# A change to a kernel

A Trainium2 kernel in Tile for eight cores. Each change is traced through the code before it is run; then its result is given, and at the end why.

## The inputs

From the reference program:

~~~python
D_MODEL = 1024
BATCH = 1
SEQ = 1024
DEPTH = 2
N_MIXERS = 2
D_TOK = 3 * D_MODEL // 4
D_MEM = D_MODEL - D_TOK
HG_EXPAND = 128
HG_HEADS = D_TOK // HG_EXPAND
HG_VDIM = D_TOK // HG_HEADS
HG_CHUNK = 64
GM_CHUNK = 128
GM_GROUPS = 6
GM_GDIM = D_TOK // GM_GROUPS
MEM_LEN = 256
MEM_HEADS = 4
MEM_HDIM = D_MEM // MEM_HEADS
D_FF = -(-8 * D_MODEL // (3 * 256)) * 256
N_A = (DEPTH + 1) // 2
N_B = DEPTH // 2
EPS = 1e-6
kernel_name = "hybrid_hgrn2_gmlp_memxattn"
_first_inputs = setup_float32
_narrow_inputs = setup_float32
~~~

The reference program's inputs, by name, type and shape, before any split over the cores:

~~~text
x: bfloat16 [1, 1024, 1024]
mem: bfloat16 [1, 256, 1024]
mix_norm: bfloat16 [2, 1024]
mem_norm: bfloat16 [2, 1024]
w_mem_kv: bfloat16 [2, 1024, 512]
w_out: bfloat16 [2, 1024, 1024]
hg_w_in: bfloat16 [1, 1024, 3328]
hg_lb: bfloat16 [3, 768]
hg_onorm: bfloat16 [1, 768]
gm_w_in: bfloat16 [1, 1024, 1792]
gm_ln_g: bfloat16 [1, 768]
gm_ln_b: bfloat16 [1, 768]
gm_ws: bfloat16 [1, 6, 128, 128]
gm_bs: bfloat16 [1, 6, 128]
ffn_norm: bfloat16 [2, 1024]
w_ffn_in: bfloat16 [2, 1024, 5632]
w_ffn_out: bfloat16 [2, 2816, 1024]
final_norm: bfloat16 [1024]
~~~

## The kernel

This version passes the check below.

~~~python
import numpy as np
import concourse.bass as bass
import concourse.tile as tile
from concourse import mybir
from concourse.replica_groups import get_cc_xor_peer_info
from concourse.libnrt import logical_to_physical_core_id, PhysicalAddress, get_dma_mask_from_physical
BF = mybir.dt.bfloat16
F32 = mybir.dt.float32
H16 = mybir.dt.float16
U16 = mybir.dt.uint16
ACTF = mybir.ActivationFunctionType
ALU = mybir.AluOpType
AX = mybir.AxisListType
P = 128
D = 1024
KO = 8
NB = 2
T = 256
HPC = 3
DT = 384
FF = 2816
FH = 1408
NFT = 11
EPS = 1e-6
CHUNKS = [(0, 3), (3, 3), (6, 3), (9, 2)]
def input_shard_spec():
    return {
        "x": (None, ("core_a", "core_b"), None),
        "w_ffn_out": (None, "hbm", None),
    }
def _tables():
    tab = np.zeros((8, 20), np.float32)
    for r in range(8):
        j = r // 2
        for i in range(4):
            for m in range(4):
                tab[r, i * 4 + m] = 1.0 if i < m < j else 0.0
            tab[r, 16 + i] = 0.0 if i < j else -1.0e4
    cst = np.zeros((P, 128 + 32), np.float32)
    cst[:, 0:128] = np.eye(P)
    return tab, cst
def _peer(arm, rank):
    base = arm.logical - arm.logical % 8
    phys = logical_to_physical_core_id(base + rank, arm.node_id_4)
    pa = PhysicalAddress.from_phys(phys, node_id=arm.node_id_4)
    return dict(pid=pa.pnc, routing_id=pa.rid, dma_engine_mask=get_dma_mask_from_physical(arm.pa.phys, phys))
def kernel(tc, ins, outs):
    nc = tc.nc
    PSUM = bass.MemoryType.PSUM
    pools = [
        tc.tile_pool(name="cst", bufs=1),
        tc.tile_pool(name="wts", bufs=1),
        tc.tile_pool(name="act", bufs=1),
        tc.tile_pool(name="wrk", bufs=2),
        tc.tile_pool(name="ps", bufs=1, space=PSUM),
    ]
    from contextlib import ExitStack
    with ExitStack() as es:
        cst, wts, act, wrk, ps = [es.enter_context(p) for p in pools]
        _body(tc, nc, ins, outs, cst, wts, act, wrk, ps)
def _body(tc, nc, ins, outs, cst, wts, act, wrk, ps):
    V, S, PE, G, SY = nc.vector, nc.scalar, nc.tensor, nc.gpsimd, nc.sync
    tab_np, _ = _tables()
    tab = nc.inline_tensor(tab_np, name="grp_tab")
    STW = 3 * 128 + 6
    st_s = act.tile([P, STW], BF, name="st_s")
    st_r = act.tile([P, 4, STW], BF, name="st_r")
    px = [act.tile([P, D], BF, name=f"px{b}") for b in range(NB)]
    rx = [[act.tile([P, D], BF, name=f"rx{e}{b}") for b in range(NB)] for e in range(2)]
    rx = rx + rx
    ls_s = [act.tile([P, 2], F32, name=f"ls_s{b}") for b in range(NB)]
    ls_r = [act.tile([P, 2], F32, name=f"ls_r{b}") for b in range(NB)]
    gat = [act.tile([P, 3, D], BF, name=f"gat{b}") for b in range(NB)]
    ones = cst.tile([P, 256], BF, name="ones")
    V.memset(ones[:], 1.0)
    ident32 = cst.tile([P, P], F32, name="ident32")
    V.memset(ident32[:], 0.0)
    tri = cst.tile([P, P], F32, name="tri")
    V.memset(tri[:], 1.0)
    rows = cst.tile([48, P], BF, name="rows")
    for n_, name in enumerate(("mix_norm", "ffn_norm", "mem_norm")):
        G.dma_start(out=rows[16 * n_:16 * n_ + 16, :], in_=ins[name][:, :].rearrange("l (k p) -> (l k) p", p=P))
    G.affine_select(out=ident32[:], in_=ident32[:], compare_op=ALU.not_equal, fill=1.0, base=0,
                    pattern=[[-1, P]], channel_multiplier=1)
    G.affine_select(out=tri[:], in_=tri[:], compare_op=ALU.is_ge, fill=0.0, base=0,
                    pattern=[[1, P]], channel_multiplier=-1)
    mhalf = cst.tile([P, 4], F32, name="mhalf")
    V.memset(mhalf[:], -0.5)
    gv = [gat[b][:].rearrange("p a b -> p (a b)").bitcast(F32) for b in range(NB)]
    V.memset(gv[0], 0.0)
    ident = cst.tile([P, P], BF, name="ident")
    ident16 = cst.tile([P, P], H16, name="ident16")
    V.tensor_copy(ident[:], ident32[:])
    V.tensor_copy(ident16[:], ident32[:])
    G.memset(st_r[:].rearrange("p a b -> p (a b)").bitcast(F32), 0.0)
    V.memset(gv[1][:, 0:840], 0.0)
    G.memset(gv[1][:, 840:1536], 0.0)
    shared = [st_r[:], ls_r[0][:], ls_r[1][:], gat[0][:], gat[1][:]] + [rx[e][b][:] for e in range(2) for b in range(NB)]
    with tc.collective(replica_groups=[list(range(8))], shared_outs=shared, sems=31) as cc:
        ET = mybir.EngineType
        with tc.manual_schedule(engines={ET.PE, ET.Activation, ET.DVE, ET.Pool, ET.SP}):
            _main(tc, nc, ins, outs, cst, wts, act, wrk, ps, cc, tab,
                  st_s, st_r, px, rx, ls_s, ls_r, gat, ident32, tri, ones, rows, ident, ident16, mhalf)
def _main(tc, nc, ins, outs, cst, wts, act, wrk, ps, cc, tab, st_s, st_r, px, rx, ls_s, ls_r, gat, ident32, tri, ones, rows, ident, ident16, mhalf):
    V, S, PE, G, SY = nc.vector, nc.scalar, nc.tensor, nc.gpsimd, nc.sync
    POOL = mybir.EngineType.Pool
    sem_st, sem_g = cc.sems[0], [[cc.sems[11], cc.sems[12]], [cc.sems[29], cc.sems[30]]]
    sem_ls = [cc.sems[1], cc.sems[2]]
    sem_x = [[[cc.sems[[3, 13, 21][p] + 2 * e + b] for p in range(3)] for b in range(NB)] for e in range(4)]
    def bank(tag, dt=F32, name=None):
        n = 512 if dt == F32 else 1024
        return ps.tile([P, n], dt, tag=tag, bufs={"mm": 3, "acc": 3, "tr": 1, "wu": 1}[tag], name=name or tag)
    xb = [act.tile([P, D], BF, tag=f"xf{b}", name=f"xb{b}") for b in range(NB)]
    SY.dma_start(out=xb[0][:], in_=ins["x"][0, 0:P, :])
    S.dma_start(out=xb[1][:], in_=ins["x"][0, P:2 * P, :])
    S.preload_act_table_set("natural_log_exp_and_others")
    pid = SY.snap(SY.partition_id())
    h = SY.snap(pid % 2)
    h384 = SY.snap(h * DT)
    h128 = SY.snap(h * P)
    h1408 = SY.snap(h * FH)
    w0 = ins["hg_w_in"][0]
    w1 = ins["gm_w_in"][0]
    dmas = []
    def wdma(out, in_):
        d = SY.dma_start(out=out, in_=in_)
        if len(dmas) >= 6:
            tc.add_manual_dep(d.ins, dmas[-6].ins.name,
                              mybir.DependencyInfo(mybir.DependencyClass.Sync, mybir.DependencyReason.DATA), reason="few in flight")
        dmas.append(d)
    def ko(ap):
        return ap.rearrange("(o p) n -> p o n", p=P)
    def slot(name):
        return wts.tile([P, KO * DT], BF, tag="wch", bufs=13, name=name)
    def cols_load(name, parts):
        t = slot(name)
        v = t[:].rearrange("p (o n) -> p o n", o=KO)
        for c, n, src in parts:
            m = 4 if n > P else 2
            for q in range(m):
                o = slice(q * KO // m, (q + 1) * KO // m)
                wdma(v[:, o, c:c + n], ko(src)[:, o, :])
        return v
    row4 = cst.tile([4, DT], BF, name="row4")
    SY.dma_start(out=row4[0:3, :], in_=ins["hg_lb"][:, bass.ds(h384, DT)])
    SY.dma_start(out=row4[3:4, :], in_=ins["hg_onorm"][0:1, bass.ds(h384, DT)])
    wf = cols_load("wf", [(0, DT, w0[:, bass.ds(h384 + 768, DT)])])
    memb = [act.tile([P, D], BF, tag="xbn", bufs=2, name=f"memb{b}") for b in range(2)]
    for b in range(2):
        SY.dma_start(out=memb[b][:], in_=ins["mem"][0, b * P:(b + 1) * P, :])
    wv = cols_load("wv", [(0, DT, w0[:, bass.ds(h384 + 1536, DT)])])
    wq = cols_load("wq", [(0, DT, w0[:, bass.ds(h384, DT)])])
    wm = []
    for l in range(2):
        qsrc = [(0, P, w0[:, bass.ds(h128 + 3072, P)])] if l == 0 else []
        wm.append(cols_load(f"wm{l}", qsrc + [(P, P, ins["w_mem_kv"][l][:, bass.ds(h128, P)]),
                                       (2 * P, P, ins["w_mem_kv"][l][:, bass.ds(h128 + 256, P)])]))
    wg = cols_load("wg", [(0, DT, w0[:, bass.ds(h384 + 2304, DT)])])
    tabt = cst.tile([P, 20], F32, name="tabt")
    SY.dma_start(out=tabt[:], in_=tab[bass.ds(pid, 1), :].broadcast_to([P, 20]))
    def load_wo(l):
        w = slot(f"wo{l}")
        v = w[:].rearrange("p (k n) -> p k n", k=3)
        m = wts.tile([P, D], BF, tag="wom", bufs=2, name=f"wom{l}")
        src = ins["w_out"][l, bass.ds(h384, DT), :].rearrange("(k p) n -> p k n", p=P)
        for k in range(3):
            wdma(v[:, k, :], src[:, k, :])
        wdma(m[:], ins["w_out"][l, bass.ds(h128 + 768, P), :])
        return lambda k, c: v[:, k, c] if k < 3 else m[:, c]
    def load_ffi(l):
        r = []
        for (c0, n) in CHUNKS:
            r.append([cols_load(f"ffi{l}{c0}{gu}", [(0, n * P, ins["w_ffn_in"][l][:, bass.ds(h1408 + (gu * FF + c0 * P), n * P)])])
                      for gu in range(2)])
        return r
    def load_ffo(l):
        r = []
        for (c0, n) in CHUNKS:
            v = slot(f"ffo{l}{c0}")[:].rearrange("p (k n) -> p k n", k=3)
            for k in range(n):
                wdma(v[:, k, :], ins["w_ffn_out"][l, (c0 + k) * P:(c0 + k + 1) * P, :])
            r.append(v)
        return r
    wo0 = load_wo(0)
    lng = cst.tile([P, 2, DT], BF, name="lng")
    SY.dma_start(out=lng[:, 0, :], in_=ins["gm_ln_g"][0:1, bass.ds(h384, DT)].broadcast_to([P, DT]))
    SY.dma_start(out=lng[:, 1, :], in_=ins["gm_ln_b"][0:1, bass.ds(h384, DT)].broadcast_to([P, DT]))
    h3 = SY.snap(h * 3)
    wsr = cst.tile([P, HPC, P], BF, name="wsr")
    SY.dma_start(out=wsr[:], in_=ins["gm_ws"][0, bass.ds(h3, 3), :, :].rearrange("g t s -> t g s"))
    bsr = cst.tile([1, DT], BF, name="bsr")
    SY.dma_start(out=bsr[:], in_=ins["gm_bs"][0:1, bass.ds(h3, 3), :].rearrange("o g t -> o (g t)"))
    gfin = cst.tile([P, D], BF, name="gfin")
    SY.dma_start(out=gfin[:], in_=ins["final_norm"][0:D].unsqueeze(0).broadcast_to([P, D]))
    ffi0 = load_ffi(0)
    ffo0 = load_ffo(0)
    wv1 = cols_load("wv1", [(0, DT, w1[:, bass.ds(h384 + 768, DT)])])
    wqm1 = wts.tile([P, KO, P], BF, tag="wom", bufs=2, name="wqm1")
    wdma(wqm1[:], ko(w1[:, bass.ds(h128 + 1536, P)]))
    wu1 = cols_load("wu1", [(0, DT, w1[:, bass.ds(h384, DT)])])
    wo1 = load_wo(1)
    ffi1 = load_ffi(1)
    ffo1 = load_ffo(1)
    def rsqrt(out, in_, eps, scale=1.0):
        t = wrk.tile([P, 4], F32, tag="rsq", bufs=4, name="rsq")
        n = in_.shape[-1]
        V.tensor_scalar(t[:, 0:n], in_, scale, eps, ALU.mult, ALU.add)
        G.tensor_tensor(out, t[:, 0:n], mhalf[:, 0:n], ALU.pow)
    def n_sq(xt):
        ss = wrk.tile([P, 1], F32, tag="ss", bufs=3, name="ss")
        junk = wrk.tile([P, D], BF, tag="junk", bufs=1, name="junk")
        S.activation(junk[:], xt, ACTF.Square, accum_out=ss[:])
        return ss
    def n_rs(ss):
        r = wrk.tile([P, 1], F32, tag="rstd", bufs=4, name="rstd")
        rsqrt(r[:], ss[:], EPS, 1.0 / D)
        return r
    def n_xn(xt, r, out=None):
        xn = out if out is not None else wrk.tile([P, D], H16, tag="xn", bufs=2, name="xn")[:]
        V.tensor_scalar(xn, xt, r[:], None, ALU.mult)
        return xn
    def t_half(xn, half, tag="mm"):
        pt = bank(tag)
        for k in range(4):
            kk = half * 4 + k
            PE.matmul(pt[:, k * P:(k + 1) * P], lhsT=xn[:, kk * P:(kk + 1) * P], rhs=ident16[:], start=True, stop=True)
        return pt
    def t_evac(pt, half, g, out):
        V.tensor_tensor(out[:, half * 4:half * 4 + 4, :], pt[:].rearrange("p (k t) -> p k t", k=4),
                        g[:, half * 4:half * 4 + 4].unsqueeze(2).to_broadcast([P, 4, P]), ALU.mult)
    def norm_T(xn, g, out):
        for half in range(2):
            t_evac(t_half(xn, half), half, g, out)
    def hT_tile(b, name):
        return act.tile([P, KO, P], H16, tag=f"hT{b}", name=name)
    def mm_k(out, w, c0, n, rhs):
        for k in range(KO):
            PE.matmul(out, lhsT=w[:, k, c0:c0 + n], rhs=rhs[:, k, :], start=(k == 0), stop=(k == KO - 1))
    def send_pair(dst, src, sem, wait=2200):
        for arm in tc.SwitchCoreId([POOL], n=128):
            cc.remote_dma(dst, src, remote_sem=sem, **_peer(arm, (arm.logical % 8) ^ 1))
        cc.wait_inc(sem, 16, acquire=[dst], expected_ns=wait)
    wbank = bank("wu")
    def warm(n):
        for _ in range(n):
            PE.matmul(wbank[:, 0:256], lhsT=ones[:, 0:P], rhs=ones[:, 0:256], start=True, stop=True)
    warm(22)
    ss = [n_sq(xb[b][:]) for b in range(NB)]
    rA = n_rs(ss[0])
    xnA = n_xn(xb[0][:], rA)
    rB = n_rs(ss[1])
    rps = bank("tr", BF)
    PE.transpose(rps[:, 0:48], rows[:], ident[0:48, 0:48])
    cols = cst.tile([P, 48], F32, name="cols")
    V.tensor_copy(cols[:], rps[:, 0:48])
    gmix = [cols[:, 0:8], cols[:, 8:16]]
    gffn = [cols[:, 16:24], cols[:, 24:32]]
    gmem = [cols[:, 32:40], cols[:, 40:48]]
    hT = [hT_tile(b, f"hT0{b}") for b in range(NB)]
    pts = [t_half(xnA, 0), t_half(xnA, 1)]
    t_evac(pts[0], 0, gmix[0], hT[0])
    xnB = n_xn(xb[1][:], rB)
    t_evac(pts[1], 1, gmix[0], hT[0])
    r4 = bank("tr", BF)
    for k in range(3):
        PE.transpose(r4[:, 4 * k:4 * k + 4], row4[:, k * P:(k + 1) * P], ident[0:4, 0:4])
    pts = [t_half(xnB, 0), t_half(xnB, 1)]
    c4 = cst.tile([P, 4, 3], F32, name="c4")
    V.tensor_copy(c4[:], r4[:, 0:12].rearrange("p (k d) -> p d k", d=4))
    hl = c4[:, 0:3, :]
    onrm = c4[:, 3, :]
    lbt = cst.tile([P, 6, 3], F32, name="lbt")
    mx = lbt[:, 0, :]
    V.tensor_tensor(mx, hl[:, 0, :], hl[:, 1, :], ALU.max)
    V.tensor_tensor(mx, mx, hl[:, 2, :], ALU.max)
    V.tensor_tensor(lbt[:, 1:4, :], hl, lbt[:, 0:1, :].to_broadcast([P, 3, 3]), ALU.subtract)
    S.activation(lbt[:, 1:4, :], lbt[:, 1:4, :], ACTF.Exp)
    S.preload_act_table_set("sigmoid_and_others")
    for half in range(2):
        t_evac(pts[half], half, gmix[0], hT[1])
    def proj_T(w, b):
        t = bank("acc")
        for i in range(HPC):
            mm_k(t[:, i * P:(i + 1) * P], w, i * P, P, hT[b])
        return t[:, 0:DT].rearrange("p (h t) -> p h t", h=HPC)
    mbig = cst.tile([P, 32], F32, name="mbig")
    mdia = cst.tile([P, 32], F32, name="mdia")
    s16 = cst.tile([P, 1], F32, name="s16")
    n16 = cst.tile([P, 1], F32, name="n16")
    mdu = cst.tile([P, 32], mybir.dt.int32, name="mdu")
    for b4 in range(4):
        G.tensor_copy(mdia[32 * b4:32 * b4 + 32, :], tri[32 * b4:32 * b4 + 32, 32 * b4:32 * b4 + 32])
    G.memset(mbig[:], 0.0)
    V.reduce_sum(s16[:], ident32[:].rearrange("p (a b c) -> p a b c", a=4, b=2)[:, :, 0, :], axis=AX.XY)
    V.tensor_scalar(n16[:], s16[:], -1.0, 1.0, ALU.mult, ALU.add)
    G.tensor_copy(mbig[:, 16:32], s16[:].to_broadcast([P, 16]))
    G.tensor_scalar(mdia[:, 16:32], mdia[:, 16:32], n16[:], None, ALU.mult)
    V.tensor_copy(mdu[:], mdia[:])
    scT = act.tile([P, NB, HPC, P], BF, name="scT")
    G.memset(scT[:].rearrange("p b h t -> p (b h t)").bitcast(F32), 0.0)
    kM = [act.tile([P, 2, 256], H16, name=f"kM{l}") for l in range(2)]
    for l in range(2):
        G.memset(kM[l][:].rearrange("p a b -> p (a b)").bitcast(F32), 0.0)
    def n_sq_v(xt):
        ss = wrk.tile([P, 1], F32, tag="ss", bufs=3, name="ssv")
        junk = wrk.tile([P, D], BF, tag="junk", bufs=1, name="junk")
        V.tensor_tensor_reduce(junk[:], xt, xt, 1.0, 0.0, ALU.mult, ALU.add, ss[:])
        return ss
    sg = act.tile([P, D], F32, tag="xr0", name="sg")[:, 0:768].rearrange("p (h t) -> p h t", h=HPC)
    fps = [proj_T(wf, b) for b in range(NB)]
    S.activation(sg[:, :, 0:P], fps[0], ACTF.Sigmoid)
    ss1 = n_sq(memb[1][:])
    S.activation(sg[:, :, P:2 * P], fps[1], ACTF.Sigmoid)
    S.preload_act_table_set("natural_log_exp_and_others")
    ssm = [n_sq_v(memb[0][:])]
    V.tensor_tensor(lbt[:, 4, :], lbt[:, 1, :], lbt[:, 2, :], ALU.add)
    V.tensor_tensor(lbt[:, 4, :], lbt[:, 4, :], lbt[:, 3, :], ALU.add)
    V.reciprocal(lbt[:, 4, :], lbt[:, 4, :])
    lb = cst.tile([P, 3, 3], F32, name="lb")
    V.tensor_tensor(lbt[:, 5, :], lbt[:, 1, :], lbt[:, 4, :], ALU.mult)
    V.tensor_scalar(lb[:, 0, :], lbt[:, 5, :], 1e-18, None, ALU.max)
    V.tensor_scalar(lb[:, 1, :], lbt[:, 5, :], -1.0, None, ALU.add)
    V.tensor_scalar(lb[:, 2, :], lbt[:, 5, :], -1.0, 1.0, ALU.mult, ALU.add)
    def mem_T_mm(k):
        pt = bank("mm")
        for u in range(2):
            for b in range(2):
                PE.matmul(pt[:, u * 256 + b * P:u * 256 + (b + 1) * P], lhsT=xm[b][:, (k + u) * P:(k + u + 1) * P], rhs=ident16[:], start=True, stop=True)
        return pt
    def mem_T_evac(l, mT, k, pt):
        for u in range(2):
            if l and u:
                V.tensor_scalar(mT[:, k + u, :], pt[:, u * 256:u * 256 + 256], gmem[l][:, k + u:k + u + 1], None, ALU.mult)
                continue
            S.activation(mT[:, k + u, :], pt[:, u * 256:u * 256 + 256], ACTF.Copy, scale=gmem[l][:, k + u:k + u + 1])
    mT0 = act.tile([P, KO, 256], H16, tag="m1", name="mT0")
    lf = [act.tile([P, DT], F32, tag=f"vg{i}", name=f"lf{i}")[:, 0:T] for i in range(2)]
    lf.append(wrk.tile([P, DT], F32, tag="sq", bufs=2, name="lf2")[:, 0:T])
    kT = act.tile([P, HPC, T], BF, tag="kT", name="kT")
    bb = act.tile([P, D], F32, tag="xr1", name="bb")[:, 0:768].rearrange("p (h t) -> p h t", h=HPC)
    for i in range(HPC):
        S.activation(lf[i], sg[:, i, :], ACTF.Ln, scale=lb[:, 2, i:i + 1], bias=lb[:, 0, i:i + 1])
        G.tensor_scalar(kT[:, i, :], sg[:, i, :], -1.0, lb[:, 1, i:i + 1], ALU.add, ALU.mult)
    ssm.append(ss1)
    rm = [n_rs(ssm[b]) for b in range(2)]
    xmt = act.tile([P, 2, D], H16, tag="m0", name="xm")
    xm = [xmt[:, b, :] for b in range(2)]
    vt = act.tile([P, NB, DT], BF, name="vt")
    def tok_proj(out, w, hTb):
        for k in range(KO):
            PE.matmul(out, lhsT=hTb[:, k, :], rhs=w[:, k, :], start=(k == 0), stop=(k == KO - 1))
    pvs = [bank("acc"), bank("acc")]
    for b in range(NB):
        tok_proj(pvs[b][:, 0:DT], wv, hT[b])
    qT = act.tile([P, HPC, T], BF, name="qT")
    pqs = [proj_T(wq, b) for b in range(2)]
    ek = act.tile([P, HPC, T], BF, tag="x32", name="ek")
    kst = act.tile([P, HPC, T], BF, tag="x16", name="kst")
    def e_kst(i):
        V.tensor_tensor(kst[:, i, :], ek[:, i, :], kT[:, i, :], ALU.mult)
    kps = [bank("mm", BF), bank("tr", BF)]
    ktk = act.tile([P, HPC, NB, P], BF, tag="kb", name="ktk")
    def state_T(i):
        t, o = kps[i // 2], (i % 2) * 256
        for b in range(NB):
            PE.transpose(t[:, o + b * P:o + (b + 1) * P], kst[:, i, b * P:(b + 1) * P], ident[:])
    for i in range(HPC):
        for b in range(NB):
            c = slice(b * P, (b + 1) * P)
            V.tensor_tensor_scan(bb[:, i, c], ones[:, 0:P], lf[i][:, c], 0.0, ALU.mult, ALU.add)
        b2 = bb[:, i, :].rearrange("p (n t) -> p n t", t=P)
        V.tensor_tensor(lf[i].rearrange("p (n t) -> p n t", t=P), b2[:, :, P - 1:P].to_broadcast([P, 2, P]), b2, ALU.subtract)
        if i < 2:
            S.activation(vt[:, i, :], pvs[i][:, 0:DT], ACTF.Copy)
        S.activation(ek[:, i, :], lf[i], ACTF.Exp)
        if i:
            e_kst(i - 1)
            state_T(i - 1)
        if i == 1:
            S.activation(qT[:, :, 0:P], pqs[0], ACTF.Copy)
    dec = act.tile([P, HPC, NB], F32, name="dec")
    blast = bb[:].rearrange("p h (b t) -> p h b t", b=NB)[:, :, :, P - 1]
    ltot = act.tile([P, HPC], F32, name="ltot")
    V.tensor_scalar(xm[0], memb[0][:], rm[0][:], None, ALU.mult)
    e_kst(2)
    S.activation(dec[:], blast, ACTF.Exp)
    S.activation(qT[:, :, P:2 * P], pqs[1], ACTF.Copy)
    V.tensor_copy(ktk[:, 0:2].rearrange("p h b k -> p (h b k)"), kps[0][:, 0:512])
    state_T(2)
    def blk(t, b, u):
        return t[:, :, b * P:(b + 1) * P].rearrange("p h (n two u) -> p h n two u", two=2, u=u)
    def blk1(t, u):
        return t[:, :, :].rearrange("p h (n two u) -> p h n two u", two=2, u=u)
    def lvl_sub(hh, b):
        n = 64 // hh
        d = wrk.tile([P, HPC, P], F32, tag="dd", bufs=6, name=f"d{hh}")
        bv, dv = blk(bb, b, hh), blk1(d, hh)
        ref = bv[:, :, :, 0, hh - 1:hh].to_broadcast([P, HPC, n, hh])
        G.tensor_tensor(dv[:, :, :, 0, :], ref, bv[:, :, :, 0, :], ALU.subtract)
        G.tensor_tensor(dv[:, :, :, 1, :], bv[:, :, :, 1, :], ref, ALU.subtract)
        return d
    def mid_sub(b):
        d = wrk.tile([P, HPC, P], F32, tag="dd", bufs=6, name="db")
        b48 = bb[:, :, b * P:(b + 1) * P].rearrange("p h (n t) -> p h n t", t=16)
        G.tensor_tensor(d[:].rearrange("p h (n t) -> p h n t", t=16), b48, b48[:, :, :, 7:8].to_broadcast([P, HPC, 8, 16]), ALU.subtract)
        return d
    def lvl_exp(d, scale=1.0, e=None):
        e = wrk.tile([P, HPC, P], BF, tag="ee", bufs=4, name="e") if e is None else e
        S.activation(e[:], d, ACTF.Exp, scale=scale)
        return e
    xs = {hh: act.tile([P, HPC, T], BF, tag=f"x{hh}", name=f"x{hh}") for hh in (64, 32)}
    def lvl_mul(hh, b, e):
        ev, ov, kv, qv_ = blk1(e, hh), blk(xs[hh], b, hh), blk(kT, b, hh), blk(qT, b, hh)
        V.tensor_tensor(ov[:, :, :, 0, :], ev[:, :, :, 0, :], kv[:, :, :, 0, :], ALU.mult)
        V.tensor_tensor(ov[:, :, :, 1, :], ev[:, :, :, 1, :], qv_[:, :, :, 1, :], ALU.mult)
    d64 = lvl_sub(64, 0)
    V.tensor_copy(ktk[:, 2].rearrange("p b k -> p (b k)"), kps[1][:, 0:256])
    V.tensor_tensor(ltot[:], blast[:, :, 0], blast[:, :, 1], ALU.add)
    V.tensor_copy(st_s[:, 384:387], ltot[:])
    V.tensor_tensor(st_s[:, 387:390], ltot[:], st_s[:, 384:387], ALU.subtract)
    SA = act.tile([P, HPC, P], BF, name="SA")
    Sps = [bank("acc") for _ in range(3)]
    def state_mm(i, b):
        o = Sps[b][:, i * P:(i + 1) * P] if i < 2 else Sps[2][:, b * P:(b + 1) * P]
        PE.matmul(o, lhsT=ktk[:, i, b, :], rhs=vt[:, b, i * P:(i + 1) * P], start=True, stop=True)
        return o
    so = {(i, b): state_mm(i, b) for b in range(NB) for i in range(2)}
    for b in range(NB):
        so[2, b] = state_mm(2, b)
    pq = bank("tr")
    mm_k(pq[:, 0:P], wm[0], 0, P, hT[0])
    mm_k(pq[:, P:2 * P], wm[0], 0, P, hT[1])
    e64 = lvl_exp(d64[:])
    S.activation(SA[:, 0:2, :], Sps[0][:, 0:256].rearrange("p (h v) -> p h v", h=2), ACTF.Copy)
    S.activation(SA[:, 2, :], Sps[2][:, 0:P], ACTF.Copy)
    for i in range(HPC):
        V.scalar_tensor_tensor(st_s[:, i * P:(i + 1) * P], SA[:, i, :], dec[:, i, 1:2], so[i, 1], ALU.mult, ALU.add)
    V.tensor_scalar(xm[1], memb[1][:], rm[1][:], None, ALU.mult)
    d32 = lvl_sub(32, 0)
    db = mid_sub(0)
    d16 = lvl_sub(16, 0)
    for arm in tc.SwitchCoreId([POOL], n=128):
        r = arm.logical % 8
        for xr_ in (2, 4, 6):
            cc.remote_dma(st_r[:, r // 2, :], st_s[:], remote_sem=sem_st, **_peer(arm, r ^ xr_))
        tot = sum(bin(_peer(arm, r ^ xr_)["dma_engine_mask"]).count("1") for xr_ in (2, 4, 6))
        assert tot == 32, tot
    cc.wait_inc(sem_st, 32, acquire=[st_r[:]])
    pms = {k: mem_T_mm(k) for k in (0, 2)}
    e32 = lvl_exp(d32[:])
    V.tensor_scalar(db[:], db[:], 80.0, -80.0, ALU.min, ALU.max)
    lvl_mul(64, 0, e64)
    e1 = lvl_exp(db[:])
    e16 = lvl_exp(d16[:])
    lvl_mul(32, 0, e32)
    mem_T_evac(0, mT0, 0, pms[0])
    e2 = lvl_exp(db[:], -1.0)
    xs[16] = act.tile([P, HPC, T], BF, tag="x16", name="x16")
    lvl_mul(16, 0, e16)
    mem_T_evac(0, mT0, 2, pms[2])
    pms[4] = mem_T_mm(4)
    pms[6] = mem_T_mm(6)
    qb = act.tile([P, HPC, T], BF, tag="vg0", name="qb")
    kb = act.tile([P, HPC, T], BF, tag="kb", name="kb")
    qst = act.tile([P, HPC, T], BF, tag="vg1", name="qst")
    bs = [slice(b * P, (b + 1) * P) for b in range(NB)]
    V.tensor_tensor(qb[:, :, bs[0]], e1[:], qT[:, :, bs[0]], ALU.mult)
    V.tensor_tensor(kb[:, :, bs[0]], e2[:], kT[:, :, bs[0]], ALU.mult)
    mem_T_evac(0, mT0, 4, pms[4])
    eq = lvl_exp(bb[:, :, bs[0]])
    qm0 = act.tile([P, T], H16, name="qm0")
    S.activation(qm0[:], pq[:, 0:256], ACTF.Copy)
    mem_T_evac(0, mT0, 6, pms[6])
    d64 = lvl_sub(64, 1)
    d32 = lvl_sub(32, 1)
    db1 = mid_sub(1)
    V.tensor_tensor(qst[:, :, bs[0]], eq[:], qT[:, :, bs[0]], ALU.mult)
    e64 = lvl_exp(d64[:])
    d16 = lvl_sub(16, 1)
    e32 = lvl_exp(d32[:])
    V.tensor_scalar(db1[:], db1[:], 80.0, -80.0, ALU.min, ALU.max)
    eB = []
    for u in range(2):
        t = act.tile([P, D], BF, tag="xbn", bufs=2, name=f"eB{u}")
        eB += [t[:, v * DT:(v + 1) * DT].rearrange("p (h t) -> p h t", h=HPC) for v in range(2)]
    vM = []
    def mem_kv_mm(l, mT):
        pk = bank("mm")
        mm_k(pk[:, 0:256], wm[l], P, P, mT)
        for mt in range(2):
            for k in range(KO):
                PE.matmul(pk[:, 256 + mt * P:256 + (mt + 1) * P], lhsT=mT[:, k, mt * P:(mt + 1) * P], rhs=wm[l][:, k, 256:384],
                          start=(k == 0), stop=(k == KO - 1))
        kk = kM[l]
        vv = act.tile([P, 2, P], H16, name=f"vM{l}")
        for hh in range(2):
            S.activation(kk[64 * hh:64 * hh + 64, hh, :], pk[64 * hh:64 * hh + 64, 0:256], ACTF.Copy)
        S.activation(vv[:], pk[:, 256:512].rearrange("p (a d) -> p a d", a=2), ACTF.Copy)
        vM.append(vv)
    ldt = act.tile([P, 4, HPC], F32, name="ldt")
    wl = act.tile([P, 2, 3, HPC], F32, name="wl")
    tmp = wrk.tile([P, 3, HPC, 4], F32, tag="wltmp", bufs=1, name="wltmp")
    def weights():
        V.tensor_tensor(ldt[:], st_r[:, :, 384:387], st_r[:, :, 387:390], ALU.add)
        V.tensor_tensor(tmp[:], ldt[:].rearrange("p m h -> p h m").unsqueeze(1).to_broadcast([P, 3, 3, 4]),
                        tabt[:, 0:12].rearrange("p (i m) -> p i m", i=3).unsqueeze(2).to_broadcast([P, 3, 3, 4]), ALU.mult)
        V.tensor_reduce(wl[:, 0], tmp[:], axis=AX.X, op=ALU.add)
        V.tensor_tensor(wl[:, 0], wl[:, 0], tabt[:, 16:19].unsqueeze(2).to_broadcast([P, 3, 3]), ALU.add)
        S.activation(wl[:, 0], wl[:, 0], ACTF.Exp)
        V.tensor_tensor(wl[:, 1], wl[:, 0], dec[:, :, 0].unsqueeze(1).to_broadcast([P, 3, 3]), ALU.mult)
    sw = act.tile([P, NB, 3, HPC, P], BF, name="sw")
    def weigh(b):
        for eng, s0, s1 in (((V, 0, 1), (G, 1, 3)) if b == 0 else ((G, 0, 3),)):
            eng.tensor_tensor(sw[:, b, s0:s1], st_r[:, s0:s1, 0:DT].rearrange("p s (h v) -> p s h v", h=HPC),
                              wl[:, b, s0:s1].unsqueeze(3).to_broadcast([P, s1 - s0, HPC, P]), ALU.mult)
    def scores_mm(b):
        x64, x32, x16 = xs[64], xs[32], xs[16]
        pa = bank("mm" if b else "acc")
        pbc = bank("mm")
        t0 = b * P
        for i in range(HPC):
            c = i * P
            PE.matmul(pa[0:64, c + 64:c + 128], lhsT=x64[:, i, t0:t0 + 64], rhs=x64[:, i, t0 + 64:t0 + 128], start=True, stop=True)
        for i in range(HPC):
            c = i * P
            for u in range(2):
                o = 64 * u
                PE.matmul(pa[o:o + 32, c + o + 32:c + o + 64], lhsT=x32[:, i, t0 + o:t0 + o + 32],
                          rhs=x32[:, i, t0 + o + 32:t0 + o + 64], start=True, stop=True)
        for i in range(HPC):
            for u in range(4):
                o = 32 * u
                PE.matmul(pbc[o:o + 32, i * 32:i * 32 + 32], lhsT=x16[:, i, t0 + o:t0 + o + 32],
                          rhs=x16[:, i, t0 + o:t0 + o + 32], start=True, stop=True, tile_position=(0, o))
        for i in range(HPC):
            for u in range(4):
                o = 32 * u
                PE.matmul(pbc[o:o + 32, 128 + i * 32:128 + i * 32 + 32], lhsT=kb[:, i, t0 + o:t0 + o + 32],
                          rhs=qb[:, i, t0 + o:t0 + o + 32], start=True, stop=True, tile_position=(0, o))
        return pa, pbc
    def scores_evac(b, pa, pbc):
        pa3 = pa[:, 0:384].rearrange("p (h t) -> p h t", h=3)
        dd = wrk.tile([P, HPC, 32], F32, tag="dcomp", bufs=2, name="dcomp")
        V.tensor_tensor(dd[:], pbc[:, 0:96].rearrange("p (h t) -> p h t", h=3), mbig[:].unsqueeze(1).to_broadcast([P, 3, 32]), ALU.mult)
        V.copy_predicated(dd[:], mdu[:].unsqueeze(1).to_broadcast([P, 3, 32]), pbc[:, 128:224].rearrange("p (h t) -> p h t", h=3))
        for u in range(4):
            o = 32 * u
            if u % 2:
                S.activation(scT[o:o + 32, b, :, o:o + 32], dd[o:o + 32, :, :], ACTF.Copy)
            else:
                G.tensor_copy(scT[o:o + 32, b, :, o:o + 32], dd[o:o + 32, :, :])
        S.activation(scT[0:64, b, :, 64:128], pa3[0:64, :, 64:128], ACTF.Copy)
        V.tensor_copy(scT[0:32, b, :, 32:64], pa3[0:32, :, 32:64])
        V.tensor_copy(scT[64:96, b, :, 96:128], pa3[64:96, :, 96:128])
    def attn_mm(l, qmb):
        pscore = bank("acc" if l else "mm")
        PE.matmul(pscore[:], lhsT=qmb, rhs=kM[l][:].rearrange("p h m -> p (h m)"), start=True, stop=True)
        return pscore[:].rearrange("p (h m) -> p h m", h=2)
    def attn_max(s3):
        nm = wrk.tile([P, 4], F32, tag="nm", bufs=2, name="nm")
        V.tensor_reduce(nm[:, 0:2], s3, axis=AX.X, op=ALU.max)
        V.tensor_scalar(nm[:, 0:2], nm[:, 0:2], -0.125, None, ALU.mult)
        return nm
    def attn_exp(s3, nm):
        pr = wrk.tile([P, 2, 256], H16, tag="pr", bufs=2, name="pr")
        for hh in range(2):
            S.activation(pr[:, hh, :], s3[:, hh, :], ACTF.Exp, scale=0.125, bias=nm[:, hh:hh + 1], accum_out=nm[:, 2 + hh:3 + hh])
        return pr
    def attn_div(nm, pr):
        V.reciprocal(nm[:, 2:4], nm[:, 2:4])
        for hh in range(2):
            V.tensor_scalar(pr[:, hh, :], pr[:, hh, :], nm[:, 2 + hh:3 + hh], None, ALU.mult)
    def attn_T(pr):
        pT = bank("tr", H16)
        for hh in range(2):
            for mt in range(2):
                PE.transpose(pT[:, (hh * 2 + mt) * P:(hh * 2 + mt + 1) * P], pr[:, hh, mt * P:(mt + 1) * P], ident16[:])
        prT = wrk.tile([P, 4, P], H16, tag="prT", bufs=2, name="prT")
        V.tensor_copy(prT[:].rearrange("p a t -> p (a t)"), pT[:, 0:512])
        return prT
    def attn_o(l, prT, out):
        po = bank("mm")
        for hh in range(2):
            for mt in range(2):
                PE.matmul(po[64 * hh:64 * hh + 64, 0:P], lhsT=vM[l][:, mt, 64 * hh:64 * hh + 64], rhs=prT[:, hh * 2 + mt, :],
                          start=(mt == 0), stop=(mt == 1))
        S.activation(out, po[:, 0:P], ACTF.Copy)
    hd = [act.tile([P, 4, P], BF, tag=f"hd{b}", name=f"hd0{b}") for b in range(NB)]
    gts = [act.tile([P, DT], BF, tag=f"uT{b}", name=f"gate{b}") for b in range(NB)]
    def g_proj(b):
        pg = bank("acc")
        tok_proj(pg[:, 0:DT], wg, hT[b])
        return pg
    def g_silu(b, pg):
        S.activation(gts[b][:], pg[:, 0:DT], ACTF.Silu)
    def hg_mm(b):
        po = bank("acc")
        for i in range(HPC):
            o = po[:, i * P:(i + 1) * P]
            c = slice(i * P, (i + 1) * P)
            PE.matmul(o, lhsT=scT[:, b, i, :], rhs=vt[:, b, c], start=True, stop=False)
            if b:
                PE.matmul(o, lhsT=qst[:, i, P:2 * P], rhs=SA[:, i, :], start=False, stop=False)
            for s_ in range(3):
                PE.matmul(o, lhsT=qst[:, i, b * P:(b + 1) * P], rhs=sw[:, b, s_, i, :], start=False, stop=(s_ == 2))
        return po
    def hg_norm(b, po):
        sq = wrk.tile([P, DT], F32, tag="sq", bufs=2, name="sq")
        S.activation(sq[:], po[:, 0:DT], ACTF.Square)
        ss = wrk.tile([P, 3], F32, tag="ss3", bufs=2, name="ss3")
        V.tensor_reduce(ss[:], sq[:].rearrange("p (h v) -> p h v", h=3), axis=AX.X, op=ALU.add)
        r3 = wrk.tile([P, 3], F32, tag="r3", bufs=2, name="r3")
        rsqrt(r3[:], ss[:], EPS, 1.0 / P)
        return r3
    def hg_gate(b, po, r3):
        og = wrk.tile([P, DT], BF, tag="og", bufs=2, name="og")
        for i in range(HPC):
            c = slice(i * P, (i + 1) * P)
            V.scalar_tensor_tensor(og[:, c], po[:, c], r3[:, i:i + 1], gts[b][:, c], ALU.mult, ALU.mult)
        return og
    def hg_outT(b, og):
        pT = bank("tr", BF)
        for i in range(HPC):
            PE.transpose(pT[:, i * P:(i + 1) * P], og[:, i * P:(i + 1) * P], ident[:])
        V.tensor_tensor(hd[b][:, 0:3, :], pT[:, 0:384].rearrange("p (h t) -> p h t", h=3),
                        onrm.unsqueeze(2).to_broadcast([P, 3, P]), ALU.mult)
    pa0, pbc0 = scores_mm(0)
    weights()
    weigh(0)
    e16 = lvl_exp(d16[:], e=eB[0])
    scores_evac(0, pa0, pbc0)
    e1 = lvl_exp(db1[:], e=eB[1])
    mem_kv_mm(0, mT0)
    e2 = lvl_exp(db1[:], -1.0, e=eB[2])
    po0 = hg_mm(0)
    eq = lvl_exp(bb[:, :, bs[1]], e=eB[3])
    sA = attn_mm(0, qm0[:, 0:P])
    sB = attn_mm(0, qm0[:, P:2 * P])
    pg0 = g_proj(0)
    pg1 = g_proj(1)
    lvl_mul(64, 1, e64)
    lvl_mul(32, 1, e32)
    r30 = hg_norm(0, po0)
    nmA = attn_max(sA)
    prA = attn_exp(sA, nmA)
    nmB = attn_max(sB)
    prB = attn_exp(sB, nmB)
    S.preload_act_table_set("silu_and_others")
    lvl_mul(16, 1, e16)
    V.tensor_tensor(qb[:, :, bs[1]], e1, qT[:, :, bs[1]], ALU.mult)
    V.tensor_tensor(kb[:, :, bs[1]], e2, kT[:, :, bs[1]], ALU.mult)
    attn_div(nmA, prA)
    prT = attn_T(prA)
    weigh(1)
    g_silu(0, pg0)
    g_silu(1, pg1)
    warm(3)
    attn_o(0, prT, hd[0][:, 3, :])
    pa1, pbc1 = scores_mm(1)
    V.tensor_tensor(qst[:, :, bs[1]], eq, qT[:, :, bs[1]], ALU.mult)
    og0 = hg_gate(0, po0, r30)
    warm(3)
    hg_outT(0, og0)
    warm(4)
    attn_div(nmB, prB)
    scores_evac(1, pa1, pbc1)
    xr = [act.tile([P, D], F32, tag=f"xr{b}", name=f"xr{b}") for b in range(NB)]
    HS = [slice(0, 512), slice(512, 768), slice(768, 1024)]
    XS = [slice(0, 512), slice(512, 1024)]
    def reduce_pair(e, b, mms, res_in):
        for p, sl_ in enumerate(HS):
            acc = bank("acc")
            a_ = acc[:, 0:sl_.stop - sl_.start]
            mms(a_, p)
            S.activation(px[b][:, sl_], a_, ACTF.Copy)
            V.tensor_tensor(xr[b][:, sl_], res_in[:, sl_], a_, ALU.add)
            send_pair(rx[e][b][:, sl_], px[b][:, sl_], sem_x[e][b][p])
    def out_proj(e, b, w, hdb, res):
        def mms(acc, p):
            for k in range(4):
                PE.matmul(acc, lhsT=hdb[:, k, :], rhs=w(k, HS[p]),
                          start=(k == 0), stop=(k == 3))
        reduce_pair(e, b, mms, res)
    hTn, ab = {}, {}
    def sq_half(xt, half, ss):
        junk = wrk.tile([P, D], BF, tag="junk", bufs=1, name="junk")
        S.activation(junk[:, HS[half]], xt[:, HS[half]], ACTF.Square, accum_out=ss[:, half:half + 1])
    def rs_halves(ss):
        t = wrk.tile([P, 4], F32, tag="rsq", bufs=4, name="rsq")
        r = wrk.tile([P, 1], F32, tag="rstd", bufs=4, name="rstd")
        V.tensor_scalar(t[:, 0:1], ss[:, 0:1], 1.0 / D, EPS, ALU.mult, ALU.add)
        V.tensor_scalar(t[:, 1:2], ss[:, 1:2], 1.0 / D, t[:, 0:1], ALU.mult, ALU.add)
        V.tensor_scalar(t[:, 2:3], ss[:, 2:3], 1.0 / D, t[:, 1:2], ALU.mult, ALU.add)
        G.tensor_tensor(r[:], t[:, 2:3], mhalf[:, 0:1], ALU.pow)
        return r
    def ab1(e, b, half):
        if half == 0:
            ab[b] = (act.tile([P, D], BF, tag="xbn", bufs=2, name=f"xn{e}{b}"), wrk.tile([P, 3], F32, tag="ss2", bufs=3, name="ss2"), e)
        t, ss, _ = ab[b]
        V.tensor_tensor(t[:, HS[half]], xr[b][:, HS[half]], rx[e][b][:, HS[half]], ALU.add)
        sq_half(t, half, ss)
    def ab2(b):
        t, ss, e = ab[b]
        ab[b] = (t, rs_halves(ss))
        G.tensor_tensor(xr[b][:], xr[b][:], rx[e][b][:], ALU.add)
    def ab3(b):
        t, r = ab[b]
        xn = wrk.tile([P, D], H16, tag="xn", bufs=2, name="xn")
        for sl_ in XS:
            V.tensor_scalar(xn[:, sl_], t[:, sl_], r[:], None, ALU.mult)
        ab[b] = xn[:]
    def ab4(b, g, tag="acc"):
        hTn[b] = hT_tile(b, "hn")
        p0, p1 = t_half(ab[b], 0, tag), t_half(ab[b], 1, tag)
        t_evac(p0, 0, g, hTn[b])
        for k in range(4, 8):
            S.activation(hTn[b][:, k, :], p1[:, (k - 4) * P:(k - 3) * P], ACTF.Copy, scale=g[:, k:k + 1])
    def hooks(e, b, g, ks=(0, 1, 2, 4)):
        return {("i", ks[0]): [lambda: ab1(e, b, 0), lambda: ab1(e, b, 1)], ("i", ks[1]): [lambda: ab1(e, b, 2), lambda: ab2(b)],
                ("i", ks[2]): [lambda: ab3(b)], ("i", ks[3]): [lambda: ab4(b, g)]}
    def ffn_in(l, b, hTb, ffi, hk={}, tanh=False):
        aT = act.tile([P, 16, P], BF, tag=f"m{b}", name=f"aT{l}{b}")
        tiles = [(ci, c0, j) for ci, (c0, n) in enumerate(CHUNKS) for j in range(n)]
        pts = {}
        def evac(p):
            n = min(2, NFT - 2 * p)
            pt = pts[p]
            gate, up = pt[:, 0:n * P], pt[:, 256:256 + n * P]
            aTv = aT[:, 2 * p:2 * p + n, :].rearrange("p u t -> p (u t)")
            sgt = wrk.tile([P, 256], F32, tag="sgt", bufs=2, name="sgt")
            if tanh:
                S.activation(sgt[:, 0:n * P], gate, ACTF.Tanh, scale=0.5)
                V.scalar_tensor_tensor(sgt[:, 0:n * P], sgt[:, 0:n * P], 1.0, gate, ALU.add, ALU.mult)
                V.scalar_tensor_tensor(aTv, sgt[:, 0:n * P], 0.5, up, ALU.mult, ALU.mult)
            else:
                S.activation(sgt[:, 0:n * P], gate, ACTF.Silu)
                V.tensor_tensor(aTv, sgt[:, 0:n * P], up, ALU.mult)
        early = (2,) if tanh else ()
        for c, (ci, c0, j) in enumerate(tiles):
            p, u = c // 2, c % 2
            if u == 0:
                pts[p] = bank("mm")
            for gu in range(2):
                mm_k(pts[p][:, gu * 256 + u * P:gu * 256 + (u + 1) * P], ffi[ci][gu], j * P, P, hTb)
            last = u == 1 or c == NFT - 1
            if last and p in early:
                evac(p)
            for f in hk.get(("i", c), ()):
                f()
            if last and p not in early:
                evac(p)
        return aT
    def ffn_out(l, e, b, aT, ffo, hk={}):
        for f in hk.get(("o", 0, -1), ()):
            f()
        def mms(acc, p):
            for ci, (c0, n) in enumerate(CHUNKS):
                for j in range(n):
                    c = c0 + j
                    PE.matmul(acc, lhsT=aT[:, c, :], rhs=ffo[ci][:, j, HS[p]],
                              start=(c == 0), stop=(c == NFT - 1))
                    for f in hk.get(("o", p, c), ()):
                        f()
        reduce_pair(e, b, mms, xr[b])
    out_proj(0, 0, wo0, hd[0], xb[0])
    prT = attn_T(prB)
    po1 = hg_mm(1)
    r31 = hg_norm(1, po1)
    attn_o(0, prT, hd[1][:, 3, :])
    mT1 = act.tile([P, KO, 256], H16, tag="m1", name="mT1")
    for k in range(0, KO, 2):
        mem_T_evac(1, mT1, k, mem_T_mm(k))
    ab1(0, 0, 0)
    ab1(0, 0, 1)
    ab1(0, 0, 2)
    og1 = hg_gate(1, po1, r31)
    mem_kv_mm(1, mT1)
    ab2(0)
    hg_outT(1, og1)
    ab3(0)
    wsp = bank("tr", BF)
    for g in range(HPC):
        PE.transpose(wsp[:, g * P:(g + 1) * P], wsr[:, g, :], ident[:])
    wsT = cst.tile([P, HPC, P], BF, name="wsT")
    warm(6)
    ab4(0, gffn[0])
    out_proj(0, 1, wo0, hd[1], xb[1])
    V.tensor_tensor(wsT[:], wsp[:, 0:384].rearrange("p (g t) -> p g t", g=3), tri[:].unsqueeze(1).to_broadcast([P, 3, P]), ALU.mult)
    hd1 = [act.tile([P, 4, P], BF, tag=f"hd{b}", name=f"hd1{b}") for b in range(NB)]
    vg, uT, qm1, pvv, puu, at = {}, {}, {}, {}, {}, {}
    def mix_v_mm(b):
        pv = bank("acc")
        tok_proj(pv[:, 0:DT], wv1, hTn[b])
        pvv[b] = pv
    def mix_v(b):
        pv = pvv[b]
        vg[b] = act.tile([P, DT], F32, tag=f"vg{b}", name=f"vg{b}")
        S.activation(vg[b][:], pv[:, 0:DT], ACTF.Gelu)
        st6 = wrk.tile([P, 6], F32, tag="st6", bufs=2, name="st6")
        V.bn_stats(st6[:], vg[b][:])
        V.bn_aggr(ls_s[b][:], st6[:])
        send_pair(ls_r[b][:], ls_s[b][:], sem_ls[b], None)
    def mix_q(b):
        pq_ = bank("tr")
        mm_k(pq_[:, 0:P], wqm1, 0, P, hTn[b])
        qm1[b] = act.tile([P, P], H16, name=f"qm1{b}")
        V.tensor_copy(qm1[b][:], pq_[:, 0:P])
    def mix_u_mm(b):
        pu = bank("acc")
        for i in range(HPC):
            mm_k(pu[:, i * P:(i + 1) * P], wu1, i * P, P, hTn[b])
        puu[b] = pu
    def mix_u(b):
        pu = puu[b]
        uT[b] = act.tile([P, HPC, P], BF, tag=f"uT{b}", name=f"uT{b}")
        S.activation(uT[b][:], pu[:, 0:384].rearrange("p (h t) -> p h t", h=3), ACTF.Gelu)
    def mix_ln1(b):
        sm = wrk.tile([P, 4], F32, tag="sm", bufs=2, name="sm")
        V.tensor_tensor(sm[:, 0:2], ls_s[b][:], ls_r[b][:], ALU.add)
        V.tensor_tensor(sm[:, 2:3], ls_s[b][:, 0:1], ls_r[b][:, 0:1], ALU.subtract)
        V.tensor_scalar(sm[:, 0:2], sm[:, 0:2], 0.5, None, ALU.mult)
        V.tensor_tensor(sm[:, 3:4], sm[:, 2:3], sm[:, 2:3], ALU.mult)
        V.scalar_tensor_tensor(sm[:, 1:2], sm[:, 3:4], 0.25, sm[:, 1:2], ALU.mult, ALU.add)
        rsqrt(sm[:, 3:4], sm[:, 1:2], EPS)
        vc = wrk.tile([P, DT], F32, tag="sq", bufs=2, name="vc")
        V.scalar_tensor_tensor(vc[:], vg[b][:], sm[:, 0:1], lng[:, 0, :], ALU.subtract, ALU.mult)
        return sm, vc
    def mix_ln2(b, sm, vc):
        vn = wrk.tile([P, DT], BF, tag="og", bufs=2, name="vn")
        V.scalar_tensor_tensor(vn[:], vc[:], sm[:, 3:4], lng[:, 1, :], ALU.mult, ALU.add)
        return vn
    def mix_sp(b, vn):
        psv = bank("mm")
        for g in range(HPC):
            o = psv[:, g * P:(g + 1) * P]
            PE.matmul(o, lhsT=vn[:, g * P:(g + 1) * P], rhs=wsT[:, g, :], start=True, stop=False)
            PE.matmul(o, lhsT=ones[0:1, 0:P], rhs=bsr[:, g * P:(g + 1) * P], start=False, stop=True)
        V.tensor_tensor(hd1[b][:, 0:3, :], uT[b][:], psv[:, 0:384].rearrange("p (g t) -> p g t", g=3), ALU.mult)
    def at_max(b):
        at[b] = [at[b], attn_max(at[b])]
    def at_exp(b):
        at[b] = [at[b][1], attn_exp(*at[b])]
    def at_T(b):
        at[b] = attn_T(at[b][1])
    def table(name):
        return lambda: S.preload_act_table_set(name)
    def m1_in(b):
        mix_v_mm(b)
        mix_v(b)
        mix_q(b)
        mix_u_mm(b)
        mix_u(b)
        S.preload_act_table_set("exp_and_others")
        at[b] = attn_mm(1, qm1[b][:])
    def m1_ln1(b):
        vn[b] = mix_ln1(b)
    def m1_ln2(b):
        vn[b] = mix_ln2(b, *vn[b])
    def m1_ao(b):
        attn_o(1, at[b], hd1[b][:, 3, :])
        mix_sp(b, vn[b])
    def m1_hooks(b, g):
        return {
            ("i", 5): [do(m1_in, b)],
            ("i", 6): [do(at_max, b), do(at_exp, b)],
            ("i", 7): [do(m1_ln1, b), lambda: attn_div(*at[b]), do(m1_ln2, b)],
            ("i", 8): [do(at_T, b)],
            ("i", 9): [do(m1_ao, b)],
            ("o", 0, -1): [do(out_proj, 2, b, wo1, hd1[b], xr[b])],
            ("o", 0, 9): [do(ab1, 2, b, 0)],
            ("o", 1, 2): [do(ab1, 2, b, 1)],
            ("o", 1, 4): [do(ab1, 2, b, 2), do(ab2, b), do(ab3, b)],
            ("o", 2, 6): [do(ab4, b, g, "mm")],
        }
    vn = {}
    def merge(*ds):
        r = {}
        for d in ds:
            for k, v in d.items():
                r.setdefault(k, []).extend(v)
        return r
    def do(f, *a):
        return lambda: f(*a)
    aT = ffn_in(0, 0, hTn[0], ffi0, hooks(0, 1, gffn[0], (3, 5, 6, 9)))
    S.preload_act_table_set("gelu_and_others")
    ffn_out(0, 1, 0, aT, ffo0)
    hk = merge(hooks(1, 0, gmix[1]), m1_hooks(0, gffn[1]))
    aT = ffn_in(0, 1, hTn[1], ffi0, hk, True)
    ffn_out(0, 1, 1, aT, ffo0, hk)
    S.preload_act_table_set("gelu_and_others")
    hk = merge(hooks(1, 1, gmix[1]), m1_hooks(1, gffn[1]))
    aT = ffn_in(1, 0, hTn[0], ffi1, hk, True)
    ffn_out(1, 3, 0, aT, ffo1, hk)
    S.preload_act_table_set("silu_and_others")
    fins = {}
    def fin1(b, half):
        if half == 0:
            fins[b] = wrk.tile([P, 3], F32, tag="ss2", bufs=3, name="ssf")
        V.tensor_tensor(xr[b][:, HS[half]], xr[b][:, HS[half]], rx[3][b][:, HS[half]], ALU.add)
        sq_half(xr[b], half, fins[b])
    def fin2(b):
        rs = rs_halves(fins[b])
        fin = act.tile([P, D], BF, tag=f"xf{b}", name=f"fin{b}")
        for half, sl_ in enumerate(XS):
            V.scalar_tensor_tensor(fin[:, sl_], xr[b][:, sl_], rs[:], gfin[:, sl_], ALU.mult, ALU.mult)
            for arm in tc.SwitchCoreId([POOL], n=128):
                r = arm.logical % 8
                if r >= 2 and r % 2 == b:
                    cc.remote_dma(gat[b][:, r // 2 - 1, sl_], fin[:, sl_], remote_sem=sem_g[b][half], **_peer(arm, 0))
                elif r == 0:
                    base = arm.logical
                    tot = 0
                    for q in range(2 + b, 8, 2):
                        sp = logical_to_physical_core_id(base + q, arm.node_id_4)
                        tot += bin(get_dma_mask_from_physical(sp, arm.pa.phys)).count("1")
                    cc.wait_inc(sem_g[b][half], tot, acquire=[gat[b][:, :, sl_]])
        o = outs[0][0].rearrange("(j b p) n -> b p j n", b=2, p=P)[b]
        SY.dma_start(out=o[:, 0, :], in_=fin[:])
        for half, sl_ in enumerate(XS):
            (SY if half else S).dma_start(out=o[:, 1:4, sl_], in_=gat[b][:, :, sl_])
    aT = ffn_in(1, 1, hTn[1], ffi1, {("i", 0): [do(fin1, 0, 0), do(fin1, 0, 1)], ("i", 2): [do(fin1, 0, 2)], ("i", 4): [do(fin2, 0)]})
    ffn_out(1, 3, 1, aT, ffo1, {("o", 1, 10): [do(fin1, 1, 0)], ("o", 2, 10): [do(fin1, 1, 1)]})
    fin1(1, 2)
    fin2(1)
~~~

## The check

Each version is built for the chip and then run in the instruction-level simulator with its race detector on. The run must end, and the outputs must be finite and agree with the reference within bounds. A version can fail by a data race, a semaphore race, a deadlock, NaN or inf, wrong values, a read of memory that it has not written, or a refusal by the build. The simulator fills memory that was never written with NaN and refuses most reads of bytes that still belong to an earlier tile. Tile gives a tile its slot at its first write; tiles of one tag take their slots in the order in which the code first writes them, while other ready work may be reordered; a deadlock over slots is found when the kernel is built. The race detector takes semaphore waits and drains, with what follows from them, as order. Queue order serves between TensorE's matmuls and transposes, except in the row-tile case below; on another engine it does not order a compute instruction's write after an earlier compute instruction's read, whatever the distance. It also counts as data races, when nothing orders them, two engines on one PSUM bank and 32-partition quadrant, reads included; two matmuls from different row tiles of one tiling mode into one bank and quadrant; and two Pool instructions in which different Q7 cores both read or both write the same 16 partitions, the cores being counted from each operand's start partition. A wait on an engine's compute instruction covers its earlier compute instructions. Most reads of SBUF or PSUM bytes last written under another tensor's name are refused, padding included.

## Change 1, to the kernel above

~~~diff
--- before.py
+++ after.py
@@ -674,7 +674,12 @@
             mms(a_, p)
             S.activation(px[b][:, sl_], a_, ACTF.Copy)
             V.tensor_tensor(xr[b][:, sl_], res_in[:, sl_], a_, ALU.add)
-            send_pair(rx[e][b][:, sl_], px[b][:, sl_], sem_x[e][b][p])
+        for arm in tc.SwitchCoreId([POOL], n=128):
+            to = _peer(arm, (arm.logical % 8) ^ 1)
+            for p, sl_ in enumerate(HS):
+                cc.remote_dma(rx[e][b][:, sl_], px[b][:, sl_], remote_sem=sem_x[e][b][p], **to)
+        for p, sl_ in enumerate(HS):
+            cc.wait_inc(sem_x[e][b][p], 16, acquire=[rx[e][b][:, sl_]], expected_ns=2200)
     def out_proj(e, b, w, hdb, res):
         def mms(acc, p):
             for k in range(4):
@@ -919,6 +924,7 @@
         for half, sl_ in enumerate(XS):
             (SY if half else S).dma_start(out=o[:, 1:4, sl_], in_=gat[b][:, :, sl_])
     aT = ffn_in(1, 1, hTn[1], ffi1, {("i", 0): [do(fin1, 0, 0), do(fin1, 0, 1)], ("i", 2): [do(fin1, 0, 2)], ("i", 4): [do(fin2, 0)]})
-    ffn_out(1, 3, 1, aT, ffo1, {("o", 1, 10): [do(fin1, 1, 0)], ("o", 2, 10): [do(fin1, 1, 1)]})
-    fin1(1, 2)
+    ffn_out(1, 3, 1, aT, ffo1, {})
+    for p in range(3):
+        fin1(1, p)
     fin2(1)
~~~

### Trace

1. The diff, hunk by hunk.
 - Hunk 1, `reduce_pair`: the per-piece `send_pair` is removed. After the three-piece loop, one `SwitchCoreId([POOL])` holds three `cc.remote_dma` calls, and three `cc.wait_inc` calls on `sem_x[e][b][p]` follow. It touches `px[b]`, `rx[e][b]` and Pool queue order.
 - Hunk 2, last `ffn_out`: the hooks for `fin1(1, 0)` and `fin1(1, 1)` are dropped. `fin1(1, p)` for p = 0, 1, 2 now runs after the call. It touches `xr[1]`, `rx[3][1]`, `ss2` and `junk`.

2. Slices and semaphores. `HS` gives columns 0:512, 512:768 and 768:1024, so the three sends cover disjoint parts of `px[b]` and `rx[e][b]`. Semaphore indices are `[3, 13, 21][p] + 2 * e + b`. At e=0, b=0 they are 3, 13, 21; at e=1, b=1 they are 6, 16, 24; at e=3, b=1 they are 10, 20, 28. None is used twice, and indices 0–2, 11, 12, 29 and 30 belong to others. Each semaphore receives one transfer worth 16 and has one wait for 16. The Trainium skill's DMA page warns that DMAs in flight sharing one semaphore can satisfy a wait early; here each has its own, so no wait can be met by another piece.

3. Does any send read `px` too early? `S.activation(px[b][:, sl_], a_, ACTF.Copy)` writes all three slices earlier in the code, and the sends read the same tile under its own name, so Tile records the dependency. The next write of `px[b]` belongs to the next `e` and must follow these reads. Sends of several pieces inside one arm also occur in the `st_s` exchange. Closed by the tracked write of `px`.

4. Can the cores deadlock? Manual scheduling keeps every engine in code order. Each Pool queue issues sends 0, 1, 2 and only then waits 0, 1, 2. The peer runs the same order, and no send follows a wait it helps to meet. The three matmul pieces need `acc` banks, freed by the S copy and the V add, neither of which needs a new receive. The S copy needs only the earlier send of `px[b]` to finish.

5. Does code inside the loop now read a piece before its wait? The hooks run inside `mms`, so each call matters.
 - `ffn_out(0, 1, 0, ...)`: no hooks.
 - `ffn_out(0, 1, 1, ...)`: `ab1(2, 0, *)` and `ab2(0)` read `rx[2][0]`. Its `out_proj(2, 0, ...)` ran at `("o", 0, -1)`, with all three waits done before the loop.
 - `ffn_out(1, 3, 0, ...)`: the same with `rx[2][1]`.
 - `ffn_out(1, 3, 1, ...)`: the old hooks would have read `rx[3][1]` before its waits; hunk 2 moves them after the call.
 The G work in these hooks now precedes the enclosing call's sends, but its inputs were already received. Closed.

6. `rx = rx + rx` makes e=2 reuse e=0's buffer, and e=3 reuse e=1's. Could a peer overwrite a slice still being read? The peer's Pool issues e=2 only after its three e=1 waits. The local e=1 send must therefore follow the e=0 reads by semaphore, not by issue order alone. Take `ab2(0)`: G reads `rx[0][0]`. Later in `ffn_in(0, 0, ...)`, the b=1 `rs_halves` runs a G `pow`; V waits for it in `ab3(1)`, later writes `aT`, PE reads that, S copies to `px[0]`, and the send waits for S. A wait on an engine's compute instruction covers its earlier compute instructions, so the G and V reads are ordered. For e=1 to e=3, `mix_ln1`'s G `pow` follows `ab2`; V consumes it in `mix_ln2`, then `hd1`, PE and S lead to the e=2 send. For e=1, b=1, hooks of the opposite half give the e=0 chain. Grouping only delays pieces 0 and 1; piece 2 keeps its position after the same S copy.

7. The tail. `fin1(1, 0)` allocates `fins[1]` with `half == 0`, before p = 1 and 2 use it. V adds `xr[1]` and `rx[3][1]` slices after the matching `acquire`. `fin2(1)` then reads three written columns of `ss`. `junk` is written in the same sequence as before, and tag order of `ss2` is unchanged. No value is skipped or added twice.

8. Legality and space. No tile is added. The remote sends have the same shapes and peer mask as `send_pair`, and `to` is computed inside each arm. The waits keep 16 because each send still goes to the same peer alone. No PSUM bank changes hands.

9. Finding: overlap of communication with matmuls is lost, but no ordering is. The riskiest access is the e=2 remote write over `rx[0]`, closed by the V wait on the later G `pow` that feeds `aT` and then `px`. The early `fin1` reads would have been the next risk, and hunk 2 removes them. The forecast is a pass.

Verdict before the run: it passes the check (chance of passing: 90 in 100).

### Result

The version passed the check.

## Why change 1 passed

A near version failed with a data race:

~~~text
concourse.bass_interp.WorkerRaceCondition: Worker process crashed during simulation: 1 (exit code 1), 4 (exit code 1), 6 (exit code 1), 7 (exit code 1), 8 (exit code 1)
Worker 1 raised bass_rust.RaceCondition: Multi-core race on rx11_116: prior op issued by core 1, current op issued by core 0 (detected on core 0)
READ(rx11_116) without proper synchronization with prior op WRITE(rx11_116) that updates collective_10_88 to 16, but this READ only waited on collective_10_88 >= 0.
[cut]
~~~

From that version to this one:

~~~diff
--- before.py
+++ after.py
@@ -925,5 +925,6 @@
             (SY if half else S).dma_start(out=o[:, 1:4, sl_], in_=gat[b][:, :, sl_])
     aT = ffn_in(1, 1, hTn[1], ffi1, {("i", 0): [do(fin1, 0, 0), do(fin1, 0, 1)], ("i", 2): [do(fin1, 0, 2)], ("i", 4): [do(fin2, 0)]})
-    ffn_out(1, 3, 1, aT, ffo1, {("o", 1, 10): [do(fin1, 1, 0)], ("o", 2, 10): [do(fin1, 1, 1)]})
-    fin1(1, 2)
+    ffn_out(1, 3, 1, aT, ffo1, {})
+    for p in range(3):
+        fin1(1, p)
     fin2(1)
~~~

The riskiest place is the final read of `rx[3][1]`, which is `rx[1][1]`, named `rx11`. Change 1 puts `cc.wait_inc(sem_x[e][b][p], 16, acquire=[rx[e][b][:, sl_]], expected_ns=2200)` after the loop that runs `mms(a_, p)`, so a hook called inside `mms` comes before every such line of its own `reduce_pair`.

The settled rule decides the case: here `cc.wait_inc`, without `block_collective`, executes nothing, and of this core's accesses to the acquired buffer only the later ones wait for the count. In the near version, `("o", 1, 10): [do(fin1, 1, 0)]` reads `rx[3][b][:, HS[0]]` inside the loop. Its semaphore is 3 + 2·3 + 1 = 10, which fits `collective_10_88`. The message reports a READ of `rx11_116` that waited only for `>= 0` against a remote WRITE that raises the count to 16. It does not name the line, but `fin1(1, 0)` is the only read of piece 0 that the two versions place differently.

Here `ffn_out(1, 3, 1, aT, ffo1, {})` has no hooks, and `for p in range(3):` calls `fin1(1, p)` after the waits are declared. In the kernel before the change, `send_pair` declared piece 0's wait inside the loop, before the hook. The other `ffn_out` hooks read `rx[2]`, whose `out_proj` already ran at `("o", 0, -1)`.

On a chip. No chip run of this version is shown, and a pass in the simulator leaves that open.

The trace in hindsight. Step 5 decided it: it checked each hook against the moved waits and found that the old `fin1` hooks would read too early.

Step 3's "several pieces" is false of the `st_s` exchange, which sends the whole of `st_s[:]` to three peers.

Step 4 is false in "issues sends 0, 1, 2 and only then waits 0, 1, 2": `cc.wait_inc` holds no engine. Its "needs only the earlier send" is also false: the S copy needs the matmuls into `a_` too.

Step 5's "with all three waits done before the loop" and "its inputs were already received" are false for the same reason: the waits were only declared by then, and each read of `rx[2]` itself waits for the count.

Step 6 is false in "The peer's Pool issues e=2 only after its three e=1 waits": the order comes from the peer's data path, since its `ab1` reads of `rx[1]` wait for the count and feed the `px` sent at e=2.

The pass settles, for the simulator, the doubt over reuse of `rx`.

To carry over. When a `cc.wait_inc` without `block_collective` is moved past a loop that calls hooks, check that no hook inside the loop reads the acquired buffer, because only reads after the declaration wait.
